# Later read-back of the DRAM block transposes in attention and mLSTM, and split F32R products for the mLSTM numerator

A Trainium2 kernel in Tile, reviewed for correctness before it was run.

## The reference

~~~python
import math
import jax
import jax.numpy as jnp
from jax import lax
import numpy as np
D_MODEL = 2048
BATCH = 1
SEQ = 256
DEPTH = 2
N_MIXERS = 2
ATT_HEADS = 16
ATT_HEAD_DIM = D_MODEL // ATT_HEADS
DILATED_PATTERNS = ((128, 1), (512, 4), (2048, 16))
ATT_BLOCK = 128
LSTM_HEADS = 4
LSTM_V_DIM = D_MODEL // LSTM_HEADS
LSTM_QK_DIM = LSTM_V_DIM // 2
LSTM_QK_WIDTH = LSTM_HEADS * LSTM_QK_DIM
LSTM_IN_WIDTH = 2 * LSTM_QK_WIDTH + 2 * D_MODEL + 2 * LSTM_HEADS
LSTM_CHUNK = 64
LSTM_CONV = 4
FFN_DIM = ((8 * D_MODEL // 3 + 255) // 256) * 256
FFN_CONV = 3
NORM_EPS = 1e-6
kernel_name = 'hybrid_dilated_attn_mlstm_convffn'
def rms_norm(x, g):
    xf = x.astype(jnp.float32)
    y = xf * lax.rsqrt(jnp.mean(xf * xf, axis=-1, keepdims=True) + NORM_EPS)
    return y * g.astype(jnp.float32)
def causal_dwconv(x, w, b):
    K = w.shape[0]
    S = x.shape[1]
    xp = jnp.pad(x, ((0, 0), (K - 1, 0), (0, 0)))
    y = b
    for j in range(K):
        y = y + w[j] * xp[:, j:j + S]
    return y
def dilated_branch(q, k, v, window, dil):
    B, H, S, hd = q.shape
    n_sub = -(-S // dil)
    nb = -(-n_sub // ATT_BLOCK)
    lp = nb * ATT_BLOCK
    pad = lp * dil - S
    def to_blocks(t):
        t = jnp.pad(t, ((0, 0), (0, 0), (0, pad), (0, 0)))
        t = t.reshape(B, H, lp, dil, hd).transpose(0, 1, 3, 2, 4)
        return t.reshape(B, H, dil, nb, ATT_BLOCK, hd)
    def with_prev(t):
        prev = jnp.pad(t[:, :, :, :-1], ((0, 0), (0, 0), (0, 0), (1, 0), (0, 0), (0, 0)))
        return jnp.concatenate([prev, t], axis=4)
    qb = to_blocks(q)
    kb = with_prev(to_blocks(k))
    vb = with_prev(to_blocks(v))
    s = jnp.einsum('bhrnid,bhrnjd->bhrnij', qb, kb)
    i = jnp.arange(ATT_BLOCK)[:, None]
    j = jnp.arange(2 * ATT_BLOCK)[None, :]
    dist = ATT_BLOCK + i - j
    band = (dist >= 0) & (dist <= window // dil)
    has_prev = (jnp.arange(nb) > 0)[:, None, None] | (j >= ATT_BLOCK)[None]
    valid = band[None] & has_prev
    s = jnp.where(valid, s, -jnp.inf)
    mx = jnp.max(s, axis=-1, keepdims=True)
    p = jnp.exp(s - mx)
    den = jnp.sum(p, axis=-1)
    o = jnp.einsum('bhrnij,bhrnjd->bhrnid', p, vb) / den[..., None]
    lse = mx[..., 0] + jnp.log(den)
    o = o.reshape(B, H, dil, lp, hd).transpose(0, 1, 3, 2, 4).reshape(B, H, lp * dil, hd)[:, :, :S]
    lse = lse.reshape(B, H, dil, lp).transpose(0, 1, 3, 2).reshape(B, H, lp * dil)[:, :, :S]
    return o, lse
def dilated_attention(x, norm_g, w_qkv, q_gain, k_gain, w_o):
    B, S, _ = x.shape
    h = rms_norm(x, norm_g).astype(x.dtype)
    z = (h @ w_qkv).reshape(B, S, 3, ATT_HEADS, ATT_HEAD_DIM)
    z = z.astype(jnp.float32).transpose(2, 0, 3, 1, 4)
    q = rms_norm(z[0], q_gain) * (ATT_HEAD_DIM ** -0.5)
    k = rms_norm(z[1], k_gain)
    v = z[2]
    outs = []
    lses = []
    for window, dil in DILATED_PATTERNS:
        o, l = dilated_branch(q, k, v, window, dil)
        outs.append(o)
        lses.append(l)
    wts = jax.nn.softmax(jnp.stack(lses), axis=0)
    o = jnp.einsum('gbhs,gbhsd->bshd', wts, jnp.stack(outs)).reshape(B, S, D_MODEL)
    return o.astype(x.dtype) @ w_o
def mlstm_mixer(x, norm_g, w_in, gate_bias, conv_w, conv_b, head_gain, w_out):
    B, S, _ = x.shape
    H, dk, dv, L = LSTM_HEADS, LSTM_QK_DIM, LSTM_V_DIM, LSTM_CHUNK
    QKW = LSTM_QK_WIDTH
    h = rms_norm(x, norm_g).astype(x.dtype)
    z = h @ w_in
    qk = jax.nn.silu(causal_dwconv(z[..., :2 * QKW], conv_w, conv_b)).astype(jnp.float32)
    q = qk[..., :QKW].reshape(B, S, H, dk).transpose(0, 2, 1, 3)
    k = qk[..., QKW:].reshape(B, S, H, dk).transpose(0, 2, 1, 3) * (dk ** -0.5)
    v = z[..., 2 * QKW:2 * QKW + D_MODEL].astype(jnp.float32).reshape(B, S, H, dv).transpose(0, 2, 1, 3)
    o_gate = jax.nn.sigmoid(z[..., 2 * QKW + D_MODEL:2 * QKW + 2 * D_MODEL].astype(jnp.float32))
    gates = (z[..., 2 * QKW + 2 * D_MODEL:].astype(jnp.float32) + gate_bias.astype(jnp.float32)).transpose(0, 2, 1)
    log_i = gates[:, :H]
    log_f = jax.nn.log_sigmoid(gates[:, H:])
    nc = S // L
    def chunks(t):
        return jnp.moveaxis(t.reshape((B, H, nc, L) + t.shape[3:]), 2, 0)
    causal = jnp.tril(jnp.ones((L, L), dtype=bool))
    def step(carry, inp):
        C, n, m = carry
        qc, kc, vc, lic, lfc = inp
        b = jnp.cumsum(lfc, axis=-1)
        D = jnp.where(causal, b[..., :, None] - b[..., None, :] + lic[..., None, :], -jnp.inf)
        g = b + m[..., None]
        m_t = jnp.maximum(g, jnp.max(D, axis=-1))
        P = jnp.exp(D - m_t[..., None])
        inter = jnp.exp(g - m_t)
        W = P * jnp.einsum('bhld,bhsd->bhls', qc, kc)
        num = inter[..., None] * jnp.einsum('bhld,bhde->bhle', qc, C) + jnp.einsum('bhls,bhse->bhle', W, vc)
        den = inter * jnp.einsum('bhld,bhd->bhl', qc, n) + jnp.sum(W, axis=-1)
        h_c = num / jnp.maximum(jnp.abs(den), jnp.exp(-m_t))[..., None]
        bL = b[..., -1]
        a = bL[..., None] - b + lic
        m_new = jnp.maximum(bL + m, jnp.max(a, axis=-1))
        decay = jnp.exp(bL + m - m_new)
        wts = jnp.exp(a - m_new[..., None])
        C_new = decay[..., None, None] * C + jnp.einsum('bhs,bhsd,bhse->bhde', wts, kc, vc)
        n_new = decay[..., None] * n + jnp.einsum('bhs,bhsd->bhd', wts, kc)
        return (C_new, n_new, m_new), h_c
    init = (jnp.zeros((B, H, dk, dv), jnp.float32), jnp.zeros((B, H, dk), jnp.float32), jnp.zeros((B, H), jnp.float32))
    _, hs = lax.scan(step, init, (chunks(q), chunks(k), chunks(v), chunks(log_i), chunks(log_f)))
    hs = jnp.moveaxis(hs, 0, 2).reshape(B, H, S, dv).transpose(0, 2, 1, 3)
    hs = rms_norm(hs, head_gain.reshape(H, dv)).reshape(B, S, D_MODEL) * o_gate
    return hs.astype(x.dtype) @ w_out
def conv_ffn(x, norm_g, w_up, conv_w, conv_b, w_down):
    h = rms_norm(x, norm_g).astype(x.dtype)
    u = causal_dwconv(h @ w_up, conv_w, conv_b)
    gate = u[..., :FFN_DIM]
    up = u[..., FFN_DIM:]
    return (jax.nn.silu(gate) * up) @ w_down
def setup_inputs(seed: int = 0) -> dict:
    key = jax.random.key(seed)
    ks = jax.random.split(key, 24)
    n_a = (DEPTH + 1) // 2
    n_b = DEPTH // 2
    res = (2 * DEPTH) ** -0.5
    f32 = jnp.float32
    def nrm(k, shape, scale):
        return scale * jax.random.normal(k, shape, f32)
    def gain(k, shape):
        return 1.0 + nrm(k, shape, 0.05)
    def conv_init(k, n, width, ch):
        ident = jnp.zeros((width, ch), f32).at[width - 1].set(1.0)
        return ident[None] + nrm(k, (n, width, ch), 0.3)
    x = jax.random.normal(ks[0], (BATCH, SEQ, D_MODEL), f32)
    lstm_gate_bias = jnp.concatenate([
        nrm(ks[8], (n_b, LSTM_HEADS), 0.1),
        jnp.linspace(3.0, 6.0, LSTM_HEADS, dtype=f32)[None] + nrm(ks[9], (n_b, LSTM_HEADS), 0.1)], axis=1)
    return {
        'x': x,
        'attn_norm': gain(ks[1], (n_a, D_MODEL)),
        'attn_w_qkv': nrm(ks[2], (n_a, D_MODEL, 3 * D_MODEL), D_MODEL ** -0.5),
        'attn_q_gain': gain(ks[3], (n_a, ATT_HEAD_DIM)),
        'attn_k_gain': gain(ks[4], (n_a, ATT_HEAD_DIM)),
        'attn_w_o': nrm(ks[5], (n_a, D_MODEL, D_MODEL), res * D_MODEL ** -0.5),
        'lstm_norm': gain(ks[6], (n_b, D_MODEL)),
        'lstm_w_in': nrm(ks[7], (n_b, D_MODEL, LSTM_IN_WIDTH), D_MODEL ** -0.5),
        'lstm_gate_bias': lstm_gate_bias,
        'lstm_conv_w': conv_init(ks[10], n_b, LSTM_CONV, 2 * LSTM_QK_WIDTH),
        'lstm_conv_b': nrm(ks[11], (n_b, 2 * LSTM_QK_WIDTH), 0.01),
        'lstm_head_gain': gain(ks[12], (n_b, D_MODEL)),
        'lstm_w_out': nrm(ks[13], (n_b, D_MODEL, D_MODEL), res * D_MODEL ** -0.5),
        'ffn_norm': gain(ks[14], (DEPTH, D_MODEL)),
        'ffn_w_up': nrm(ks[15], (DEPTH, D_MODEL, 2 * FFN_DIM), D_MODEL ** -0.5),
        'ffn_conv_w': conv_init(ks[16], DEPTH, FFN_CONV, 2 * FFN_DIM),
        'ffn_conv_b': nrm(ks[17], (DEPTH, 2 * FFN_DIM), 0.01),
        'ffn_w_down': nrm(ks[18], (DEPTH, FFN_DIM, D_MODEL), res * FFN_DIM ** -0.5),
    }
def reference(x, attn_norm, attn_w_qkv, attn_q_gain, attn_k_gain, attn_w_o,
              lstm_norm, lstm_w_in, lstm_gate_bias, lstm_conv_w, lstm_conv_b, lstm_head_gain, lstm_w_out,
              ffn_norm, ffn_w_up, ffn_conv_w, ffn_conv_b, ffn_w_down):
    for i in range(DEPTH):
        j = i // N_MIXERS
        if i % N_MIXERS == 0:
            x = x + dilated_attention(x, attn_norm[j], attn_w_qkv[j], attn_q_gain[j], attn_k_gain[j], attn_w_o[j])
        else:
            x = x + mlstm_mixer(x, lstm_norm[j], lstm_w_in[j], lstm_gate_bias[j], lstm_conv_w[j],
                                lstm_conv_b[j], lstm_head_gain[j], lstm_w_out[j])
        x = x + conv_ffn(x, ffn_norm[i], ffn_w_up[i], ffn_conv_w[i], ffn_conv_b[i], ffn_w_down[i])
    return x
_drawn_inputs = setup_inputs
def setup_inputs(seed=0):
    import zlib
    import numpy as np
    out = dict(_drawn_inputs(seed))
    spreads = {}
    factors = {'attn_norm': 5.086,
     'attn_q_gain': 8.0,
     'attn_k_gain': 8.0,
     'lstm_norm': 2.955,
     'lstm_conv_b': 200.0,
     'lstm_head_gain': 18.24,
     'ffn_conv_b': 8.0,
     'ffn_norm': 3.357}
    for name, (base, spread) in spreads.items():
        noise = np.random.default_rng([zlib.crc32(name.encode()), seed]).standard_normal(out[name].shape)
        drawn = base * np.exp(spread * noise) if base else spread * noise
        out[name] = jnp.asarray(drawn.astype(out[name].dtype))
    for name, factor in factors.items():
        out[name] = (out[name] * factor).astype(out[name].dtype)
    return out
~~~

## The kernel before

This version passed the check below.

~~~python
from contextlib import ExitStack
import numpy as np
import concourse.bass as bass
import concourse.tile as tile
from concourse import mybir
from concourse._compat import with_exitstack
F32 = mybir.dt.float32
F32R = mybir.dt.float32r
AF = mybir.ActivationFunctionType
ALU = mybir.AluOpType
AX = mybir.AxisListType
P = 128
S = 256
D = 2048
KT = D // P
NT = S // P
HEADS = 16
GRP = 4
LH = 4
FFN = 5632
FT = FFN // P
HALF = FT // 2
KH = HALF // 2
CUTS = (0, 6, 11, 17, 22)
EPS = 1e-6
NEG = -1e30
def _layout():
    at, n = {}, 0
    for name, w in (
        ("ident", 128), ("ones", 128), ("upper", 128), ("cnt", 384), ("neg", 384),
        ("g_ffn0", 16), ("g_lstm", 16), ("g_ffn1", 16),
        ("qk_gain", 2), ("gate_bias", 8), ("lconv", 16 * 5), ("fconv0", 88 * 4), ("fconv1", 88 * 4),
    ):
        at[name] = (n, n + w)
        n += w
    return at, n
SM, SMW = _layout()
def _constants():
    c = {}
    c["ident"] = np.eye(P, dtype=np.float32)
    c["ones"] = np.ones((P, P), np.float32)
    c["upper"] = np.triu(np.ones((P, P), np.float32))
    t = np.arange(S)[:, None]
    s = np.arange(S)[None, :]
    caus = t >= s
    cnt = (caus & (t - s <= 128)).astype(np.float32) + (caus & ((t - s) % 4 == 0)) + (caus & ((t - s) % 16 == 0))
    cnt = cnt.astype(np.float32)
    c["cnt"] = np.concatenate([cnt[:P, :P], cnt[P:, :]], axis=1)
    c["neg"] = np.where(c["cnt"] > 0, 0.0, NEG).astype(np.float32)
    m = np.where(s.T <= t.T, 0.0, NEG).astype(np.float32)
    negT = np.concatenate([m[:P, :], m[P:, P:]], axis=1)
    sel = np.zeros((P, LH, P), np.float32)
    for h in range(LH):
        sel[h, h, :] = -1.0
    return c, negT, sel.reshape(P, LH * P)
@with_exitstack
def hybrid_kernel(ctx: ExitStack, tc: tile.TileContext, x, small, negT, sel, g_attn, gain, w_qkv, w_o, w_gates, w_qk, w_vo,
                  w_out, w_up, w_down, out):
    nc = tc.nc
    PSUM = bass.MemoryType.PSUM
    const = ctx.enter_context(tc.tile_pool(name="const", bufs=1))
    wpool = ctx.enter_context(tc.tile_pool(name="wpool", bufs=2))
    work = ctx.enter_context(tc.tile_pool(name="work", bufs=2))
    psum = ctx.enter_context(tc.tile_pool(name="psum", bufs=4, space=PSUM))
    dram = ctx.enter_context(tc.tile_pool(name="dram", bufs=2, space=bass.MemoryType.DRAM))
    PART = 1024
    parts = []
    after = {}
    before = {}
    def unit(src, cols, fns):
        hold = {}
        for i, (n, f) in enumerate(zip(cols, fns)):
            parts.append((src, sum(cols), sum(cols[:i]), n, hold, f))
        return len(parts) - 1
    def load_split(in_parts, src, total, lo, n, hold, _):
        if lo == 0:
            hold["w"] = wpool.tile([P, 2048], F32, name="wst", tag="wst", bufs=4)
        if in_parts:
            nc.sync.dma_start(hold["w"][:, lo:lo + n], src[:, lo:lo + n])
        elif lo == 0:
            nc.sync.dma_start(hold["w"][:, :total], src)
        w = hold["w"][:, lo:lo + n]
        wh = wpool.tile([P, PART], F32R, name="wh", tag="wh", bufs=3)
        nc.scalar.activation(wh[:, :n], w, AF.Copy)
        wl = wpool.tile([P, PART], F32R, name="wl", tag="wl", bufs=3)
        nc.vector.tensor_tensor(wl[:, :n], w, wh[:, :n].bitcast(F32), op=ALU.subtract)
        return wh, wl
    def at(j, f):
        after.setdefault(j, []).append(f)
    xall = const.tile([P, KT, S], F32, name="xT")
    xT = [xall[:, k] for k in range(KT)]
    sm = const.tile([P, SMW], F32, name="sm")
    ga = const.tile([P, KT], F32, name="ga")
    def C(name):
        if name == "g_attn":
            return ga
        a, b = SM[name]
        return sm[:, a:b]
    ident = C("ident")
    ones = C("ones")
    def prep(k, gname):
        g = C(gname)[:, k:k + 1]
        xs = work.tile([P, 2 * S], F32R, name=f"xs{k}", tag=f"xs{k}", bufs=1)
        nc.scalar.activation(xs[:, :S], xT[k], AF.Copy, scale=g)
        nc.vector.scalar_tensor_tensor(xs[:, S:], xT[k], g, xs[:, :S].bitcast(F32),
                                       op0=ALU.mult, op1=ALU.subtract)
        return xs
    def square(k, first, sq_acc):
        if first:
            nc.scalar.activation(sq_acc, xT[k], AF.Square)
        else:
            sq = work.tile([P, S], F32, name="sq", tag="sq")
            nc.scalar.activation(sq, xT[k], AF.Square)
            nc.vector.tensor_tensor(sq_acc, sq_acc, sq, op=ALU.add)
    def inv_rms(dst, src, n):
        m = work.tile([P, 16], F32, name="ir", tag="ir")
        k = src.shape[-1]
        nc.vector.tensor_scalar(m[:, :k], src, 1.0 / n, EPS, op0=ALU.mult, op1=ALU.add)
        nc.gpsimd.tensor_tensor(dst, m[:, :k], mhalf[:, :k], op=ALU.pow)
    mhalf = const.tile([P, 16], F32, name="mhalf")
    nc.vector.memset(mhalf, -0.5)
    def col_factor(sq_acc):
        pss = psum.tile([P, 512], F32, name="pss", tag="m")
        for tt in range(NT):
            nc.tensor.matmul(pss[:, 2 * tt:2 * tt + 2], sq_acc[:, tt * P:(tt + 1) * P], ones[:, :2],
                             start=True, stop=True)
        col = work.tile([P, 4], F32, name="rcol", tag="rcol")
        inv_rms(col, pss[:, :4], D)
        st["col"] = col
    def row_factor():
        prow = psum.tile([P, 512], F32, name="prow", tag="m")
        for tt in range(NT):
            dg = work.tile([P, P], F32, name="dg", tag="dg")
            nc.vector.tensor_scalar(dg, ident, st["col"][:, 2 * tt:2 * tt + 1], None, op0=ALU.mult)
            nc.tensor.matmul(prow[:, tt * P:(tt + 1) * P], ones, dg, start=True, stop=True)
        r = work.tile([P, S], F32, name="rrow", tag="rrow", bufs=1)
        nc.scalar.activation(r, prow[:, :S], AF.Copy)
        st["row"] = r
    def mm_t(acc, wh, wl, base, ks, xs, first, last, turn=False):
        n = len(ks)
        def wide():
            for i, k in enumerate(ks):
                nc.tensor.matmul(acc, wh[:, (base + i) * P:(base + i + 1) * P], xs[k],
                                 start=first and i == 0, stop=last and i == n - 1)
        def narrow():
            for i, k in enumerate(ks):
                nc.tensor.matmul(acc[:, :S], wl[:, (base + i) * P:(base + i + 1) * P], xs[k][:, :S],
                                 start=False, stop=False)
        for step in ((narrow, wide) if last or turn else (wide, narrow)):
            step()
    def mm_b(accs, wh, wl, ks, xs, first, last, n=512):
        for xp, w in ((0, wh), (S, wh), (0, wl)):
            for i, k in enumerate(ks):
                for tt in range(NT):
                    nc.tensor.matmul(accs[tt], xs[k][:, xp + tt * P:xp + (tt + 1) * P], w[:, i * n:(i + 1) * n],
                                     start=first and xp == 0 and w is wh and i == 0,
                                     stop=last and w is wl and i == len(ks) - 1)
    def t_unit(src, ks, operand, post, split=None):
        ks = list(ks)
        cut = (len(ks) + 1) // 2
        hold = {}
        def mm(wh, wl, p):
            if p == 0:
                hold["a"] = acc_tile("acct")
            mine = ks[:cut] if p == 0 else ks[cut:]
            base = 0
            if split and split[0] in mine:
                base = mine.index(split[0])
                mm_t(hold["a"], wh, wl, 0, mine[:base], operand(), p == 0, False)
                split[1]()
            mm_t(hold["a"], wh, wl, base, mine[base:], operand(), p == 0 and base == 0, p == 1)
            if p == 1:
                post(hold["a"])
        return unit(src, (cut * P, (len(ks) - cut) * P),
                    [lambda wh, wl, p=p: mm(wh, wl, p) for p in range(2)])
    def acc_tile(name):
        return psum.tile([P, 512], F32, name=name, tag="acc")
    def add_halves(acc, name):
        t = work.tile([P, S], F32, name="ev", tag="ev")
        nc.scalar.activation(t, acc[:, S:], AF.Copy)
        z = work.tile([P, S], F32, name=name, tag="z", bufs=3)
        nc.vector.tensor_tensor(z, acc[:, :S], t, op=ALU.add)
        return z
    def residual(acc, k):
        nc.vector.tensor_tensor(xT[k], acc[:, :S], xT[k], op=ALU.add)
        nc.vector.tensor_tensor(xT[k], acc[:, S:], xT[k], op=ALU.add)
    def turn_blocks(srcs, tag, bufs):
        n = len(srcs)
        m = srcs[0].shape[-1] // P
        run = m * n * 32
        t = work.tile([P, 4, m, n, 32], F32, name="tb", tag=tag, bufs=bufs)
        for u, src in enumerate(srcs):
            nc.vector.transpose(t[:, :, :, u].rearrange("p j m r -> p m j r"),
                                src.rearrange("p (m j r) -> p m j r", m=m, j=4))
        d = dram.tile([4, 32, 4, run], F32, name=f"d{run}", tag=f"d{run}")
        for i in range(4):
            nc.gpsimd.dma_start(d[:, :, i].rearrange("j c x -> c j x"),
                                t[32 * i:32 * (i + 1)].rearrange("p j m n r -> p j (m n r)"))
        return d
    def fetch_blocks(d, dst):
        nc.gpsimd.dma_start(dst, d.rearrange("j c i x -> (j c) (i x)"))
    st = {}
    def start_attn():
        acc = work.tile([P, S], F32, name="sqacc", tag="sqacc", bufs=1)
        st["xs"] = []
        def stage(p):
            if p == 0:
                nc.scalar.dma_start(ga, g_attn)
            if p < 8:
                nc.sync.dma_start(xall[:, 2 * p:2 * p + 2], x[:, 2 * p:2 * p + 2, :])
            if p == 9:
                nc.sync.dma_start(sm, small)
        def operands(p):
            if p < 8:
                st["xs"] += [prep(k, "g_attn") for k in (2 * p, 2 * p + 1)]
            elif p < 12:
                for k in range(4 * p - 32, 4 * p - 28):
                    square(k, k == 0, acc)
        for p in range(12):
            before[p] = lambda p=p: (stage(p), operands(p))
        at(11, lambda: col_factor(acc))
    def b_chunk(src, xs_of, post):
        hold = {}
        def mm(wh, wl, q):
            if q == 0:
                hold["a"] = [acc_tile(f"accb{tt}") for tt in range(NT)]
            mm_b(hold["a"], wh, wl, (2 * q, 2 * q + 1), xs_of(), q == 0, q == 7)
            if q == 7:
                post(hold["a"])
        for q in range(4):
            j = unit(src[q], (1024, 1024), [lambda wh, wl, q=q, i=i: mm(wh, wl, 2 * q + i) for i in range(2)])
        return j
    qkT, PT, SMX = {}, {}, {}
    def qk_post(which, g):
        def post(accs):
            col = st["col"]
            ss = work.tile([P, 8], F32, name="ss", tag="ss")
            junk = work.tile([P, P], F32, name="junk", tag="junk")
            raw = work.tile([P, NT, 512], F32, name="raw", tag="tok", bufs=4)
            for tt in range(NT):
                r = col[:, 2 * tt:2 * tt + 1]
                nc.scalar.activation(raw[:, tt], accs[tt], AF.Copy, scale=r)
                for a in range(GRP):
                    nc.scalar.activation(junk, raw[:, tt, a * P:(a + 1) * P], AF.Square,
                                         accum_out=ss[:, tt * GRP + a:tt * GRP + a + 1])
            f = work.tile([P, 8], F32, name="qf", tag="qf")
            inv_rms(f, ss, P)
            if which == 0:
                nc.vector.tensor_scalar(f, f, float(P) ** -0.5, None, op0=ALU.mult)
            for tt in range(NT):
                for a in range(GRP):
                    z = raw[:, tt, a * P:(a + 1) * P]
                    nc.vector.tensor_scalar(z, z, f[:, tt * GRP + a:tt * GRP + a + 1], None, op0=ALU.mult)
            st["raw", which, g] = raw
        return post
    def qk_turn(which, g):
        raw = st.pop(("raw", which, g))
        d = turn_blocks([raw[:, tt] for tt in range(NT)], "tok", 4)
        t = work.tile([P, 1024], F32, name="td", tag="tok", bufs=4)
        fetch_blocks(d, t)
        st["td", which, g] = t
    def qk_take(which, g):
        v = st.pop(("td", which, g)).rearrange("p (i m r) -> p m i r", i=4, r=32)
        for a in range(0, GRP, 2):
            slot = ((0, 1, 20), (2, 3, 21))[which][(g * 2 + a // 2) % 3]
            t = work.tile([P, 512], F32, name=f"qkT{which}", tag=f"hid{slot}", bufs=1)
            nc.scalar.activation(t.rearrange("p (m i r) -> p m i r", m=4, i=4), v[:, 2 * a:2 * a + 4], AF.Copy,
                                 scale=C("qk_gain")[:, which:which + 1])
            for b in range(2):
                qkT[which, g * GRP + a + b] = t[:, b * S:(b + 1) * S]
    def scores(h):
        q, k = qkT.pop((0, h)), qkT.pop((1, h))
        ps = psum.tile([P, 512], F32, name="psc", tag="m")
        nc.tensor.matmul(ps[:, :P], q[:, :P], k[:, :P], start=True, stop=True)
        nc.tensor.matmul(ps[:, P:3 * P], q[:, P:], k, start=True, stop=True)
        sc = work.tile([P, 384], F32, name="sc", tag="z", bufs=3)
        nc.vector.tensor_tensor(sc, ps[:, :384], C("neg"), op=ALU.add)
        mx = work.tile([P, 4], F32, name="mx", tag="mx")
        den = work.tile([P, 4], F32, name="den", tag="den")
        e = work.tile([P, 384], F32, name="e", tag="y", bufs=3)
        p = work.tile([P, 384], F32, name="p", tag="sg", bufs=4)
        for tt, sl in ((0, slice(0, P)), (1, slice(P, 3 * P))):
            nc.vector.tensor_reduce(mx[:, tt:tt + 1], sc[:, sl], axis=AX.X, op=ALU.max)
        nc.vector.tensor_scalar(mx[:, 2:4], mx[:, 0:2], -1.0, None, op0=ALU.mult)
        for tt, sl in ((0, slice(0, P)), (1, slice(P, 3 * P))):
            nc.scalar.activation(e[:, sl], sc[:, sl], AF.Exp, bias=mx[:, 2 + tt:3 + tt])
            nc.vector.scalar_tensor_tensor(p[:, sl], e[:, sl], 1.0, C("cnt")[:, sl], op0=ALU.mult,
                                           op1=ALU.mult, accum_out=den[:, tt:tt + 1])
        nc.vector.reciprocal(den[:, 2:4], den[:, 0:2])
        for tt, sl in ((0, slice(0, P)), (1, slice(P, 3 * P))):
            nc.vector.tensor_scalar(p[:, sl], p[:, sl], den[:, 2 + tt:3 + tt], None, op0=ALU.mult)
        SMX[h] = p
    def p_turn(h):
        d = turn_blocks([SMX.pop(h)], "y", 3)
        t = work.tile([P, 384], F32, name=f"PT{h}", tag=f"hid{h + 4}", bufs=1)
        fetch_blocks(d, t)
        PT[h] = t.rearrange("p (i b r) -> p b i r", i=4, r=32)
    def v_post(g):
        def post(accs):
            v = work.tile([P, NT, 512], F32, name="vsb", tag="tok", bufs=4)
            for tt in range(NT):
                r = st["col"][:, 2 * tt:2 * tt + 1]
                if tt == 0:
                    nc.scalar.activation(v[:, tt], accs[tt], AF.Copy, scale=r)
                else:
                    nc.vector.tensor_scalar(v[:, tt], accs[tt], r, None, op0=ALU.mult)
            st["v", g] = v
        return post
    def hid_tile(k):
        return work.tile([P, 2 * S], F32R, name=f"hid{k}", tag=f"hid{k}", bufs=1)
    def pv(h):
        v = st["v", h // GRP]
        a = (h % GRP) * P
        t = PT.pop(h)
        po = psum.tile([P, 512], F32, name="po", tag="m")
        nc.tensor.matmul(po[:, :P], v[:, 0, a:a + P], t[:, 0], start=True, stop=True)
        nc.tensor.matmul(po[:, P:S], v[:, 0, a:a + P], t[:, 1], start=True, stop=False)
        nc.tensor.matmul(po[:, P:S], v[:, 1, a:a + P], t[:, 2], start=False, stop=True)
        o = hid_tile(h)
        nc.scalar.activation(o[:, :S], po[:, :S], AF.Copy)
        nc.vector.tensor_tensor(o[:, S:], po[:, :S], o[:, :S].bitcast(F32), op=ALU.subtract)
        HID[h] = o
    HID = {}
    def attn_units():
        for c in range(8):
            g, which = c // 2, c % 2
            post = qk_post(which, g)
            if c == 0:
                j = b_chunk([w_qkv[c, q] for q in range(4)], lambda: st["xs"], lambda accs: st.update(first=accs))
                at(12, lambda post=post: post(st.pop("first")))
                at(j + 8, lambda: qk_turn(0, 0))
                at(j + 13, lambda: qk_take(0, 0))
            else:
                j = b_chunk([w_qkv[c, q] for q in range(4)], lambda: st["xs"], post)
                at(j + 4, lambda which=which, g=g: qk_turn(which, g))
                at(j + 9, lambda which=which, g=g: qk_take(which, g))
            if which == 1:
                for a in range(GRP):
                    at(j + 10 + 2 * a, lambda h=g * GRP + a: scores(h))
                    at(j + 14 + 2 * a, lambda h=g * GRP + a: p_turn(h))
        for g in range(4):
            j = b_chunk([w_qkv[8 + g, q] for q in range(4)], lambda: st["xs"], v_post(g))
            if g < 3:
                for a in range(GRP):
                    at(j + 2 + a, lambda h=g * GRP + a: pv(h))
    def out_units(w, split_at, late, done):
        for n in range(KT):
            def post(acc, n=n):
                residual(acc, n)
                done(n)
            t_unit(w[n], range(KT), lambda: HID, post, (split_at, late) if n == 0 else None)
    def next_prep(gname, row, tag):
        def done(n):
            if n == 0:
                st["sq"] = work.tile([P, S], F32, name="sqacc", tag="sqacc", bufs=1)
                st["nxs"] = []
            st["nxs"].append(prep(n, gname))
            square(n, n == 0, st["sq"])
            if n == KT - 1:
                st["xs"] = st["nxs"]
        return done
    waiting = []
    def staged(first, post):
        if first:
            col_factor(st["sq"])
            waiting.append(post)
            return
        if waiting:
            row_factor()
            waiting.pop()()
        post()
    def conv_evac(acc, name, cname, idx, taps):
        z = add_halves(acc, name + "z")
        nc.vector.tensor_tensor(z, z, st["row"], op=ALU.mult)
        y = work.tile([P, S], F32, name=name + "y", tag="y", bufs=3)
        c = C(cname)
        b = idx * (taps + 1)
        nc.scalar.activation(y, z, AF.Identity, bias=c[:, b + taps:b + taps + 1],
                             scale=c[:, b + taps - 1:b + taps])
        for d in range(1, taps):
            w = c[:, b + taps - 1 - d:b + taps - d]
            nc.vector.scalar_tensor_tensor(y[:, d:], z[:, :S - d], w, y[:, d:], op0=ALU.mult, op1=ALU.add)
        return y
    def ffn_units(layer, done):
        fc = f"fconv{layer}"
        for half in range(2):
            for i in range(HALF):
                for s in range(2):
                    def post(acc, i=i, s=s, half=half):
                        y = conv_evac(acc, "gu"[s], fc, 2 * (half * HALF + i) + s, 3)
                        if s == 0:
                            g = work.tile([P, S], F32, name="sg", tag="sg", bufs=4)
                            nc.scalar.activation(g, y, AF.Silu)
                            st["sg"] = g
                        else:
                            pr = work.tile([P, S], F32, name="pr", tag="pr")
                            nc.vector.tensor_tensor(pr, st["sg"], y, op=ALU.mult)
                            o = hid_tile(i)
                            nc.scalar.activation(o[:, :S], pr, AF.Copy)
                            nc.vector.tensor_tensor(o[:, S:], pr, o[:, :S].bitcast(F32), op=ALU.subtract)
                            HID[i] = o
                    t_unit(w_up[layer, half * HALF + i, s], range(KT), lambda: st["xs"],
                           lambda acc, post=post, f=not (half or i or s): staged(f, lambda: post(acc)))
            for n in range(KT):
                hold = {}
                def mm(wh, wl, p, n=n, half=half, hold=hold):
                    if p == 0:
                        hold["a"] = acc_tile("acct")
                    ks = range(CUTS[p], CUTS[p + 1])
                    mm_t(hold["a"], wh, wl, 0, ks, HID, p == 0, p == 3, p == 1)
                    if p == 3:
                        residual(hold["a"], n)
                        if half == 1:
                            done(n)
                for q in range(2):
                    cols = [(CUTS[2 * q + i + 1] - CUTS[2 * q + i]) * P for i in range(2)]
                    unit(w_down[layer, half, n, q], cols,
                         [lambda wh, wl, p=2 * q + i, mm=mm: mm(wh, wl, p) for i in range(2)])
    LQ, LW, LV = {}, {}, {}
    def gates():
        wst = work.tile([P, KT, 8], F32, name="gw", tag="gw", bufs=1)
        nc.sync.dma_start(wst, w_gates)
        w = work.tile([P, KT, 16], F32R, name="gws", tag="gws", bufs=1)
        nc.scalar.activation(w[:, :, :8], wst, AF.Copy)
        nc.vector.tensor_tensor(w[:, :, 8:], wst, w[:, :, :8].bitcast(F32), op=ALU.subtract)
        st["gw"] = w
    def gate_product():
        xs = st["xs"]
        pg = psum.tile([P, 512], F32, name="pg", tag="m")
        for k in range(KT):
            nc.tensor.matmul(pg[:16], st["gw"][:, k], xs[k], start=k == 0, stop=k == KT - 1)
        st["sel"] = work.tile([P, LH * P], F32R, name="sel", tag="hid21", bufs=1)
        nc.gpsimd.dma_start(st["sel"], sel)
        st["negT"] = work.tile([P, 384], F32, name="negT", tag="hid20", bufs=1)
        nc.sync.dma_start(st["negT"], negT)
        g = work.tile([16, 2, S], F32, name="gT", tag="hid15", bufs=1)
        nc.scalar.activation(g.rearrange("p a b -> p (a b)"), pg[:16], AF.Copy)
        st["gT"] = g
    def gate_logs():
        pt = psum.tile([P, 512], F32, name="pgt", tag="m")
        for tt in range(NT):
            for a in range(2):
                c = (2 * tt + a) * 16
                nc.tensor.transpose(pt[:, c:c + 16], st["gT"][:, a, tt * P:(tt + 1) * P], ident[:16, :16])
        g = work.tile([P, NT, 8], F32, name="gg", tag="gg", bufs=1)
        nc.vector.tensor_reduce(g, pt[:, :64].rearrange("p (t a c) -> p t c a", t=NT, a=4), axis=AX.X, op=ALU.add)
        for tt in range(NT):
            nc.vector.scalar_tensor_tensor(g[:, tt], g[:, tt], st["col"][:, 2 * tt:2 * tt + 1], C("gate_bias"),
                                           op0=ALU.mult, op1=ALU.add)
        li, fp = g[:, :, 0:LH], g[:, :, LH:]
        lf = work.tile([P, NT, LH], F32, name="lf", tag="lf", bufs=1)
        t = work.tile([P, NT, LH], F32, name="lt", tag="lt", bufs=1)
        nc.scalar.activation(t, fp, AF.Abs)
        nc.scalar.activation(t, t, AF.Exp, scale=-1.0)
        nc.scalar.activation(t, t, AF.Ln, bias=ones[:, 0:1])
        nc.vector.tensor_scalar(lf, fp, 0.0, None, op0=ALU.min)
        nc.vector.tensor_tensor(lf, lf, t, op=ALU.subtract)
        st["gl"] = li, lf
    def gate_sums():
        li, lf = st["gl"]
        pf = psum.tile([P, 512], F32, name="pf", tag="m")
        up = C("upper")
        nc.tensor.matmul(pf[:, 0:4], up, lf[:, 0], start=True, stop=True)
        nc.tensor.matmul(pf[:, 4:8], ones, lf[:, 0], start=True, stop=False)
        nc.tensor.matmul(pf[:, 4:8], up, lf[:, 1], start=False, stop=True)
        F = work.tile([P, NT, LH], F32, name="Fc", tag="Fc", bufs=1)
        nc.vector.tensor_copy(F, pf[:, :8].rearrange("p (a b) -> p a b", a=NT))
        c = work.tile([P, NT, LH], F32, name="cc", tag="cc", bufs=1)
        nc.vector.tensor_tensor(c, li, F, op=ALU.subtract)
        st["gF"] = F, c
    def gate_max():
        F, c = st["gF"]
        pc = psum.tile([P, 512], F32, name="pc", tag="m")
        for tt in range(NT):
            nc.tensor.transpose(pc[:LH, tt * P:(tt + 1) * P], c[:, tt], ident)
        ab = [work.tile([LH, S], F32, name=f"cm{i}", tag=("hid14", "hid11")[i], bufs=1) for i in range(2)]
        nc.vector.tensor_scalar(ab[0], pc[:LH, :S], 0.0, None, op0=ALU.max)
        d, cur = 1, 0
        while d < S:
            a, b = ab[cur], ab[1 - cur]
            nc.vector.tensor_copy(b[:, :d], a[:, :d])
            nc.vector.tensor_tensor(b[:, d:], a[:, d:], a[:, :S - d], op=ALU.max)
            cur, d = 1 - cur, 2 * d
        st["gM"] = ab[cur]
    def gate_split():
        M = st["gM"]
        m2 = work.tile([LH, 2, S], F32R, name="m2", tag="hid15", bufs=1)
        nc.scalar.activation(m2[:, 0], M, AF.Copy)
        nc.vector.tensor_tensor(m2[:, 1], M, m2[:, 0].bitcast(F32), op=ALU.subtract)
        st["m2"] = m2
    def gate_weights(h):
        (F, c), M, m2 = st["gF"], st["gM"], st["m2"]
        pm = psum.tile([P, 512], F32, name="pm", tag="m")
        for i in range(2):
            nc.tensor.matmul(pm[:, :S], st["sel"][:LH, h * P:(h + 1) * P], m2[:, i], start=i == 0, stop=i == 1)
        ar = work.tile([P, 384], F32, name=f"ar{h}", tag=f"hid{16 + h}", bufs=1)
        nc.vector.tensor_tensor(ar[:, :S], pm[:, :S], st["negT"][:, :S], op=ALU.add)
        nc.vector.tensor_tensor(ar[:, S:], pm[:, P:S], st["negT"][:, S:], op=ALU.add)
        for tt, sl in ((0, slice(0, S)), (1, slice(S, 384))):
            nc.scalar.activation(ar[:, sl], ar[:, sl], AF.Exp, bias=c[:, tt, h:h + 1])
        st.setdefault("E", []).append(ar)
        if h < LH - 1:
            return
        pmc = psum.tile([P, 512], F32, name="pmc", tag="m")
        for tt in range(NT):
            nc.tensor.transpose(pmc[:, tt * LH:(tt + 1) * LH], M[:, tt * P:(tt + 1) * P], ident[:LH, :LH])
        en = work.tile([P, NT, LH], F32, name="en", tag="en", bufs=1)
        nc.vector.tensor_tensor(en, pmc[:, :8].rearrange("p (a b) -> p a b", a=NT), F, op=ALU.add)
        nc.scalar.activation(en, en, AF.Exp, scale=-1.0)
        st["en"] = en
    def lstm_w(h):
        ps = psum.tile([P, 512], F32, name="pls", tag="m")
        for i in range(2):
            q, k = LQ[0, h, i], LQ[1, h, i]
            nc.tensor.matmul(ps[:, :S], k[:, :P], q, start=i == 0, stop=i == 1)
        for i in range(2):
            q, k = LQ[0, h, i], LQ[1, h, i]
            nc.tensor.matmul(ps[:, S:384], k[:, P:], q[:, P:], start=i == 0, stop=i == 1)
        w = st["E"][h]
        nc.vector.scalar_tensor_tensor(w, ps[:, :384], 1.0 / 16.0, w, op0=ALU.mult, op1=ALU.mult)
        LW[h] = w
        gb = work.tile([P, 512], F32, name="gainb", tag="gainb")
        nc.sync.dma_start(gb, bass.AP(tensor=gain.tensor, offset=gain.offset + h * 512, ap=[[0, P], [1, 512]]))
        st["gain", h] = gb
    def lstm_num(h):
        w, v = LW[h], LV[h]
        pd = psum.tile([P, 512], F32, name="pd", tag="m")
        pn = [psum.tile([P, 512], F32, name=f"pn{tt}", tag="m") for tt in range(NT)]
        blk = {(0, 0): w[:, :P], (0, 1): w[:, P:S], (1, 1): w[:, S:384]}
        for tt in range(NT):
            for s in range(tt + 1):
                nc.tensor.matmul(pn[tt], blk[s, tt], v[:, s], start=s == 0, stop=s == tt)
                nc.tensor.matmul(pd[:, 2 * tt:2 * tt + 2], blk[s, tt], ones[:, :2], start=s == 0, stop=s == tt)
        num = work.tile([P, NT, 512], F32, name="num", tag="tok", bufs=4)
        ss = work.tile([P, 2], F32, name="lss", tag="lss")
        dn = work.tile([P, 4], F32, name="ldn", tag="ldn")
        for tt in range(NT):
            nc.scalar.activation(num[:, tt], pn[tt], AF.Square, accum_out=ss[:, tt:tt + 1])
            nc.scalar.activation(num[:, tt], pn[tt], AF.Copy)
        d4 = pd[:, :4].rearrange("p (a b) -> p a b", b=2)
        dd = dn.rearrange("p (a b) -> p a b", b=2)
        nc.scalar.activation(dd, d4, AF.Abs)
        nc.vector.tensor_tensor(dn[:, 0:2], dd[:, :, 0], st["en"][:, :, h], op=ALU.max)
        nc.vector.reciprocal(dn[:, 2:4], dn[:, 0:2])
        nc.vector.tensor_tensor(ss, ss, dn[:, 2:4], op=ALU.mult)
        nc.vector.tensor_tensor(ss, ss, dn[:, 2:4], op=ALU.mult)
        f = work.tile([P, 2], F32, name="lf2", tag="lf2")
        inv_rms(f, ss, 512)
        nc.vector.tensor_tensor(f, f, dn[:, 2:4], op=ALU.mult)
        for tt in range(NT):
            nc.vector.scalar_tensor_tensor(num[:, tt], num[:, tt], f[:, tt:tt + 1],
                                           st["gain", h], op0=ALU.mult, op1=ALU.mult)
        st["num", h] = num
    def lv_post(h):
        def post(accs):
            v = work.tile([P, NT, 512], F32, name="vsb", tag="tok", bufs=4)
            for tt in range(NT):
                r = st["col"][:, 2 * tt:2 * tt + 1]
                if tt == 0:
                    nc.scalar.activation(v[:, tt], accs[tt], AF.Copy, scale=r)
                else:
                    nc.vector.tensor_scalar(v[:, tt], accs[tt], r, None, op0=ALU.mult)
            LV[h] = v
        return post
    def lo_post(h):
        def post(accs):
            o = work.tile([P, NT, 512], F32, name="osb", tag="tok", bufs=4)
            num = st["num", h]
            for tt in range(NT):
                nc.scalar.activation(o[:, tt], accs[tt], AF.Sigmoid, scale=st["col"][:, 2 * tt:2 * tt + 1])
                nc.vector.tensor_tensor(o[:, tt], o[:, tt], num[:, tt], op=ALU.mult)
            st["hs", h] = o
        return post
    def hs_transpose(h):
        o = st.pop(("hs", h))
        for a in range(4):
            pt = psum.tile([P, 512], F32, name="pth", tag="m")
            for tt in range(NT):
                nc.tensor.transpose(pt[:, tt * P:(tt + 1) * P], o[:, tt, a * P:(a + 1) * P], ident)
            t = hid_tile(4 * h + a)
            nc.scalar.activation(t[:, :S], pt[:, :S], AF.Copy)
            nc.vector.tensor_tensor(t[:, S:], pt[:, :S], t[:, :S].bitcast(F32), op=ALU.subtract)
            HID[4 * h + a] = t
    def hs_turn(h):
        o = st.pop(("hs", h))
        d = turn_blocks([o[:, tt] for tt in range(NT)], "tok", 4)
        t = work.tile([P, 1024], F32, name="td", tag="tok", bufs=4)
        fetch_blocks(d, t)
        st["td", h] = t
    def hs_take(h):
        v = st.pop(("td", h)).rearrange("p (i a t r) -> p a t i r", i=4, a=4, r=32)
        for a in range(4):
            t = hid_tile(4 * h + a)
            hi = t[:, :S].rearrange("p (t i r) -> p t i r", t=NT, i=4)
            nc.scalar.activation(hi, v[:, a], AF.Copy)
            nc.vector.tensor_tensor(t[:, S:].rearrange("p (t i r) -> p t i r", t=NT, i=4), v[:, a], hi.bitcast(F32),
                                    op=ALU.subtract)
            HID[4 * h + a] = t
    def lstm_units():
        for n in range(KT):
            which, h, i = n // 8, (n % 8) // 2, n % 2
            def post(acc, n=n, which=which, h=h, i=i):
                y = conv_evac(acc, "g", "lconv", n, 4)
                t = work.tile([P, S], F32, name=f"lq{n}", tag=f"hid{4 * h + 2 * which + i}", bufs=1)
                nc.scalar.activation(t, y, AF.Silu)
                LQ[which, h, i] = t
            side = {0: gate_product, 2: gate_logs, 4: gate_sums, 6: gate_max, 8: gate_split,
                    **{9 + h: lambda h=h: gate_weights(h) for h in range(LH)}}.get(n)
            def finish(acc, post=post, n=n, side=side):
                staged(n == 0, lambda: post(acc))
                if side:
                    side()
            t_unit(w_qk[n], range(KT), lambda: st["xs"], finish)
        for h in range(LH):
            j = b_chunk([w_vo[h, 0, q] for q in range(4)], lambda: st["xs"], lv_post(h))
            at(j - 5, lambda h=h: lstm_w(h))
            at(j + 2, lambda h=h: lstm_num(h))
            j = b_chunk([w_vo[h, 1, q] for q in range(4)], lambda: st["xs"], lo_post(h))
            if h < LH - 1:
                at(j + 2, lambda h=h: hs_turn(h))
                at(j + 7, lambda h=h: hs_take(h))
    zr = work.tile([P, 512], F32R, name="zr", tag="pr")
    nc.vector.memset(zr.bitcast(F32), 0.0)
    pz = psum.tile([P, 512], F32, name="pz", tag="m")
    for _ in range(16):
        nc.tensor.matmul(pz, zr[:, :P], zr, start=True, stop=True)
    attn_units()
    out_units(w_o, 12, lambda: [pv(h) for h in range(12, 16)], next_prep("g_ffn0", True, "a"))
    ffn_units(0, next_prep("g_lstm", True, "b"))
    lstm_units()
    out_units(w_out, 12, lambda: hs_transpose(3), next_prep("g_ffn1", True, "c"))
    def store(n):
        nc.scalar.dma_start(out[:, n, :], xT[n])
    ffn_units(1, store)
    start_attn()
    before[40] = gates
    AHEAD = 2
    ready = {}
    for j in range(len(parts) + AHEAD):
        if j < len(parts):
            before.get(j, lambda: None)()
            ready[j] = load_split(j < 4, *parts[j])
        i = j - AHEAD
        if i >= 0:
            for f in after.get(i, []):
                f()
            parts[i][-1](*ready.pop(i))
def _tiles(w, kts, n):
    K, N = w.shape
    a = w.reshape(K // (kts * P), kts, P, N // n, n)
    return np.ascontiguousarray(a.transpose(3, 0, 2, 1, 4)).reshape(N // n, K // (kts * P), P, kts * n)
def kernel(**inputs):
    import concourse.bacc as _bacc
    from concourse.bass_utils import run_bass_kernel_spmd as _run
    I = {k: np.asarray(v) for k, v in inputs.items()}
    def chan(v):
        return v.reshape(-1, P).T
    small = np.empty((P, SMW), np.float32)
    def put(name, a):
        lo, hi = SM[name]
        small[:, lo:hi] = a
    consts, negT, sel = _constants()
    for name, a in consts.items():
        put(name, a)
    put("g_ffn0", chan(I["ffn_norm"][0]))
    put("g_ffn1", chan(I["ffn_norm"][1]))
    put("g_lstm", chan(I["lstm_norm"][0]))
    put("qk_gain", np.stack([I["attn_q_gain"][0], I["attn_k_gain"][0]], axis=1))
    put("gate_bias", np.broadcast_to(I["lstm_gate_bias"][0], (P, 8)))
    lc = np.concatenate([I["lstm_conv_w"][0], I["lstm_conv_b"][0][None]], axis=0)
    put("lconv", lc.reshape(5, 16, P).transpose(2, 1, 0).reshape(P, -1))
    for layer in range(2):
        fc = np.concatenate([I["ffn_conv_w"][layer], I["ffn_conv_b"][layer][None]], axis=0)
        put(f"fconv{layer}", fc.reshape(4, 2, FT, P).transpose(3, 2, 1, 0).reshape(P, -1))
    w_qkv = I["attn_w_qkv"][0]
    order = [c for g in range(4) for c in (g, 4 + g)] + [8 + g for g in range(4)]
    w_qkv = _tiles(w_qkv, 4, 512)[order]
    w_in = I["lstm_w_in"][0]
    qk = _tiles(w_in[:, :2048], KT, P)[:, 0]
    vo = _tiles(w_in[:, 2048:6144], 4, 512).reshape(2, LH, 4, P, 2048).transpose(1, 0, 2, 3, 4)
    up = np.stack([_tiles(w, KT, P)[:, 0].reshape(2, FT, P, 2048).transpose(1, 0, 2, 3) for w in I["ffn_w_up"]])
    down = np.stack([_tiles(w, KH, P).reshape(KT, 2, 2, P, KH * P).transpose(1, 0, 2, 3, 4) for w in I["ffn_w_down"]])
    arrays = {
        "x": np.ascontiguousarray(I["x"][0].T.reshape(KT, P, S).transpose(1, 0, 2)),
        "small": small,
        "negT": negT,
        "sel": sel,
        "g_attn": np.ascontiguousarray(chan(I["attn_norm"][0])),
        "gain": np.ascontiguousarray(I["lstm_head_gain"][0]),
        "w_qkv": np.ascontiguousarray(w_qkv),
        "w_o": _tiles(I["attn_w_o"][0], KT, P)[:, 0],
        "w_gates": np.ascontiguousarray(w_in[:, 6144:].reshape(KT, P, 8).transpose(1, 0, 2)),
        "w_qk": qk,
        "w_vo": np.ascontiguousarray(vo),
        "w_out": _tiles(I["lstm_w_out"][0], KT, P)[:, 0],
        "w_up": np.ascontiguousarray(up),
        "w_down": np.ascontiguousarray(down),
    }
    nc = _bacc.Bacc("TRN2", target_bir_lowering=False, num_devices=1)
    args = {}
    feed = {}
    for name, a in arrays.items():
        feed[f"in_{name}"] = np.ascontiguousarray(a)
        args[name] = nc.dram_tensor(f"in_{name}", a.shape, F32, kind="ExternalInput").ap()
    args["out"] = nc.dram_tensor("out_0", (P, KT, S), F32, kind="ExternalOutput").ap()
    with tile.TileContext(nc) as tc:
        hybrid_kernel(tc, **args)
    r = _run(nc, [feed], core_ids=[0])
    o = r.results[0]["out_0"]
    return np.ascontiguousarray(np.asarray(o).transpose(1, 0, 2).reshape(D, S).T).reshape(1, S, D)
~~~

## The change

The change gives the transposes that go through DRAM more time between `qk_turn` or `hs_turn` and the matching take, and moves `scores` and `p_turn` later, in the first three head groups by the same four parts as `qk_take`. For the last head group the scores are spaced one part apart, so that the probabilities are still ready for the output projection. In the mLSTM, the weights and V are each split into an F32R high and low part, and the numerator is formed from three F32R products in place of a full F32 matmul. The denominator keeps the F32 weights.

~~~diff
--- before.py
+++ after.py
@@ -328,17 +328,18 @@
             if c == 0:
                 j = b_chunk([w_qkv[c, q] for q in range(4)], lambda: st["xs"], lambda accs: st.update(first=accs))
                 at(12, lambda post=post: post(st.pop("first")))
                 at(j + 8, lambda: qk_turn(0, 0))
-                at(j + 13, lambda: qk_take(0, 0))
+                at(j + 17, lambda: qk_take(0, 0))
             else:
                 j = b_chunk([w_qkv[c, q] for q in range(4)], lambda: st["xs"], post)
                 at(j + 4, lambda which=which, g=g: qk_turn(which, g))
-                at(j + 9, lambda which=which, g=g: qk_take(which, g))
+                at(j + 13, lambda which=which, g=g: qk_take(which, g))
             if which == 1:
+                step = 2 if g < 3 else 1
                 for a in range(GRP):
-                    at(j + 10 + 2 * a, lambda h=g * GRP + a: scores(h))
-                    at(j + 14 + 2 * a, lambda h=g * GRP + a: p_turn(h))
+                    at(j + 14 + step * a, lambda h=g * GRP + a: scores(h))
+                    at(j + 18 + step * a, lambda h=g * GRP + a: p_turn(h))
         for g in range(4):
             j = b_chunk([w_qkv[8 + g, q] for q in range(4)], lambda: st["xs"], v_post(g))
             if g < 3:
                 for a in range(GRP):
@@ -517,21 +518,29 @@
             q, k = LQ[0, h, i], LQ[1, h, i]
             nc.tensor.matmul(ps[:, S:384], k[:, P:], q[:, P:], start=i == 0, stop=i == 1)
         w = st["E"][h]
         nc.vector.scalar_tensor_tensor(w, ps[:, :384], 1.0 / 16.0, w, op0=ALU.mult, op1=ALU.mult)
-        LW[h] = w
+        hi = work.tile([P, 384], F32R, name="lwh", tag="z", bufs=3)
+        nc.scalar.activation(hi, w, AF.Copy)
+        lo = work.tile([P, 384], F32R, name="lwl", tag="y", bufs=3)
+        nc.vector.tensor_tensor(lo, w, hi.bitcast(F32), op=ALU.subtract)
+        LW[h] = w, hi, lo
         gb = work.tile([P, 512], F32, name="gainb", tag="gainb")
         nc.sync.dma_start(gb, bass.AP(tensor=gain.tensor, offset=gain.offset + h * 512, ap=[[0, P], [1, 512]]))
         st["gain", h] = gb
     def lstm_num(h):
-        w, v = LW[h], LV[h]
+        (w, wh, wl), (vh, vl) = LW[h], LV[h]
         pd = psum.tile([P, 512], F32, name="pd", tag="m")
         pn = [psum.tile([P, 512], F32, name=f"pn{tt}", tag="m") for tt in range(NT)]
-        blk = {(0, 0): w[:, :P], (0, 1): w[:, P:S], (1, 1): w[:, S:384]}
+        blk = {(0, 0): slice(0, P), (0, 1): slice(P, S), (1, 1): slice(S, 384)}
         for tt in range(NT):
             for s in range(tt + 1):
-                nc.tensor.matmul(pn[tt], blk[s, tt], v[:, s], start=s == 0, stop=s == tt)
-                nc.tensor.matmul(pd[:, 2 * tt:2 * tt + 2], blk[s, tt], ones[:, :2], start=s == 0, stop=s == tt)
+                b = blk[s, tt]
+                for i, (a, v) in enumerate(((wh, vh), (wh, vl), (wl, vh))):
+                    nc.tensor.matmul(pn[tt], a[:, b], v[:, s], start=s == 0 and i == 0, stop=s == tt and i == 2)
+        for tt in range(NT):
+            for s in range(tt + 1):
+                nc.tensor.matmul(pd[:, 2 * tt:2 * tt + 2], w[:, blk[s, tt]], ones[:, :2], start=s == 0, stop=s == tt)
         num = work.tile([P, NT, 512], F32, name="num", tag="tok", bufs=4)
         ss = work.tile([P, 2], F32, name="lss", tag="lss")
         dn = work.tile([P, 4], F32, name="ldn", tag="ldn")
         for tt in range(NT):
@@ -552,16 +561,15 @@
                                            st["gain", h], op0=ALU.mult, op1=ALU.mult)
         st["num", h] = num
     def lv_post(h):
         def post(accs):
-            v = work.tile([P, NT, 512], F32, name="vsb", tag="tok", bufs=4)
+            hi, lo = [work.tile([P, NT, 512], F32R, name=n, tag="tok", bufs=4) for n in ("vh", "vl")]
             for tt in range(NT):
                 r = st["col"][:, 2 * tt:2 * tt + 1]
-                if tt == 0:
-                    nc.scalar.activation(v[:, tt], accs[tt], AF.Copy, scale=r)
-                else:
-                    nc.vector.tensor_scalar(v[:, tt], accs[tt], r, None, op0=ALU.mult)
-            LV[h] = v
+                nc.scalar.activation(hi[:, tt], accs[tt], AF.Copy, scale=r)
+                nc.vector.scalar_tensor_tensor(lo[:, tt], accs[tt], r, hi[:, tt].bitcast(F32),
+                                               op0=ALU.mult, op1=ALU.subtract)
+            LV[h] = hi, lo
         return post
     def lo_post(h):
         def post(accs):
             o = work.tile([P, NT, 512], F32, name="osb", tag="tok", bufs=4)
@@ -617,9 +625,9 @@
             at(j + 2, lambda h=h: lstm_num(h))
             j = b_chunk([w_vo[h, 1, q] for q in range(4)], lambda: st["xs"], lo_post(h))
             if h < LH - 1:
                 at(j + 2, lambda h=h: hs_turn(h))
-                at(j + 7, lambda h=h: hs_take(h))
+                at(j + 10, lambda h=h: hs_take(h))
     zr = work.tile([P, 512], F32R, name="zr", tag="pr")
     nc.vector.memset(zr.bitcast(F32), 0.0)
     pz = psum.tile([P, 512], F32, name="pz", tag="m")
     for _ in range(16):
~~~

## The check

The check is the build for the chip, then a run in the instruction-level simulator with its race detector on. The run must end, and the outputs must be finite and agree with the reference within bounds. The ways it can end:

A. it passes
B. a data race: two accesses to the same memory (SBUF, PSUM or DRAM) that nothing orders, a PSUM bank conflict among them
C. a semaphore race: a wait that different increments can meet, or an increment or clear that is not ordered with a wait and can change what the wait sees
D. deadlock or hang: instructions wait on each other for ever, whether the build finds the cycle, the simulator stops, or the run times out
E. NaN or inf turns up in an output or on the way
F. wrong values: finite, but they differ from the reference by more than the check allows
G. a read of memory that was never written or still holds another tile's data, or an access out of bounds
H. the build refuses the kernel: no space, an operand or instruction that the hardware rules do not allow, or a check of the builder such as low-precision accumulation
I. the chip stops the program with an error

## The review, before the run

**Part numbers.** `attn_units` runs first, so chunk c holds parts 8c to 8c+7 and `b_chunk` returns j = 8c+7. The V chunks start at part 64, so V group 0 returns j = 71. The output units start at part 96. For c ≥ 1, turns fall at 8c+11 and takes now at 8c+20. Scores of groups 0 to 2 fall at 16g+29+2a, and those of group 3 at 77 to 80.

**`tok`, four slots, attention.** At each turn the live tiles are the previous `td`, the current `raw` and the new `tb`, which is three. `raw2` at part 23 joins `td0` and `td1`, again three. Safe.

**`hid0..3`, `hid20` and `hid21`, one slot each.** These hold q and k, each tile covering two heads, and tile u shares its slot with u+3. `qk_take(0, g)` at 16g+20 follows the last score of group g−1 at 16g+19. `qk_take(1, g)` at 16g+28 precedes the first score of its own group. Within q and k the rotation holds.

The tags `hid0..3` also hold attention outputs, through `o = hid_tile(h)` in `pv`. `pv(0..3)` are registered with `at(j + 2 + a, ...)` at j = 71, so they run at parts 73, 74, 75 and 76. The last k take is c = 7, j = 63, `at(j + 13, ...)`, which is part 76. It used to be `j + 9`, part 72, ahead of every `pv`.

For which = 1, g = 3, a = 0 the slot index is (3·2+0) % 3 = 0, so the tag is `hid2`. The code's write order on `hid2` is therefore:
- the k tile of heads 6 and 7;
- the output of `pv(2)` at part 75;
- the k tile of heads 12 and 13 at part 76.

`HID[2]` is read by every output unit, so its slot is not released until the matmuls of n = 15 have run. Output unit 0 calls `pv(12..15)` in its `late` hook. `pv(12)` needs `PT[12]`, hence `p_turn(12)`, hence `scores(12)`, hence the k tile that is waiting for `hid2`. That is a closed cycle.

Reordering other ready work does not help, because tiles of one tag get their first write in code order.

The other three tags do not close a cycle. On `hid0` and `hid1`, `pv(0)` and `pv(1)` precede the scores that free the q tiles, but those tiles are written at part 68. The matmuls in `scores` can therefore run and release them. The old version had this mild inversion and passed. On `hid3` the take is registered before `pv(3)` in the list for part 76, so the order is right.

**`sg`, `z`, `y`.** Group 3 holds four `p` tiles before the first `p_turn` at 81, and `sg` has four slots. The new `lwh` and `lwl` are 384 wide, like `sc` and `e`, and one pair lives at a time, from `lstm_w(h)` to `lstm_num(h)`. Safe.

**`tok` in the mLSTM.** `td`, `vh`, `vl` and `num` could meet, which is four. `hs_take(h)` is also registered before `lstm_num(h+1)` on the same part, so three are live. The last `hs_take`, h = 2, falls at offset 57 from the first V part, before the output units at 64. Safe.

**PSUM.** `pn[tt]` starts at s = 0, i = 0 and stops at s = tt, i = 2, alone in its bank. The `pd` groups run one after the other. `lstm_num` holds three of four `m` banks. Safe.

**Operands and dtypes.** The F32R rounding goes through ACT Copy and a DVE subtract with a bitcast, the pattern of `load_split`. The `lo` instruction has one PSUM tensor. Both matmul operands are F32R.

**Numerics.** Only the wl·vl product is dropped, as elsewhere in the kernel.

**Races.** There are no manual semaphores. Tile orders the accesses.

Least trust: `hid2` at parts 75 and 76.

A 3%, B 1%, C 0.5%, D 92%, E 0.5%, F 1%, G 1%, H 1%, I 0%

Forecast: D

## The result

The version deadlocked.

~~~text
DeadlockException: Deadlock detected!
Tile gainb_12476 (needed by I-12477, InstDMACopy from kernel.py::528) is waiting for a slot of tag 'gainb' (without tag= or offset=, a tile's tag is its name) of pool 'work' (bufs=2); all of that tag's slots are held by gainb_11778, gainb_12121.
Tile hid0_2143 (needed by I-2144, InstActivation from kernel.py::320) is waiting for a slot of tag 'hid0' (without tag= or offset=, a tile's tag is its name) of pool 'work' (bufs=1); all of that tag's slots are held by qkT0_2028.
Tile hid1_2168 (needed by I-2169, InstActivation from kernel.py::320) is waiting for a slot of tag 'hid1' (without tag= or offset=, a tile's tag is its name) of pool 'work' (bufs=1); all of that tag's slots are held by qkT0_2030.
Tile qkT1_2212 (needed by I-2213, InstActivation from kernel.py::267) is waiting for a slot of tag 'hid2' of pool 'work' (bufs=1); all of that tag's slots are held by hid2_2191.
Tile hid3_2220 (needed by I-2221, InstActivation from kernel.py::320) is waiting for a slot of tag 'hid3' (without tag= or offset=, a tile's tag is its name) of pool 'work' (bufs=1); all of that tag's slots are held by qkT1_2214.
Tile wh_2761 (needed by I-2762, InstActivation from kernel.py::84) is waiting for a slot of tag 'wh' (without tag= or offset=, a tile's tag is its name) of pool 'wpool' (bufs=3); all of that tag's slots are held by wh_2703, wh_2719, wh_2740.
Tile wst_2969 (needed by I-2970, InstDMACopy from kernel.py::81) is waiting for a slot of tag 'wst' (without tag= or offset=, a tile's tag is its name) of pool 'wpool' (bufs=4); all of that tag's slots are held by wst_2738, wst_2816, wst_2867, wst_2918.
If the tiles on a line above must be live at the same time, raise bufs= for their tag or give some of them another tag.
  line 714, in kernel: with tile.TileContext(nc) as tc:
~~~

## The repair

A later version passed the same check. Against the failing version:

~~~diff
--- before.py
+++ after.py
@@ -262,7 +262,7 @@
     def qk_take(which, g):
         v = st.pop(("td", which, g)).rearrange("p (i m r) -> p m i r", i=4, r=32)
         for a in range(0, GRP, 2):
-            slot = ((0, 1, 20), (2, 3, 21))[which][(g * 2 + a // 2) % 3]
+            slot = ((0, 1, 20), (2, 3, 21))[which][(g * 2 + a // 2) % 3] if g < 3 else 16 + 2 * which + a // 2
             t = work.tile([P, 512], F32, name=f"qkT{which}", tag=f"hid{slot}", bufs=1)
             nc.scalar.activation(t.rearrange("p (m i r) -> p m i r", m=4, i=4), v[:, 2 * a:2 * a + 4], AF.Copy,
                                  scale=C("qk_gain")[:, which:which + 1])
~~~

## Why

**Lines at fault.** The k tiles of the last head group were taken later, by `at(j + 13, lambda which=which, g=g: qk_take(which, g))`, while the slot table in `qk_take` stayed as it was. That table gives k the tags `hid2`, `hid3` and `hid21`. `pv` writes its outputs into `hid0` to `hid15`, so also into `hid2` and `hid3`, through `o = hid_tile(h)`, and each tag has `bufs=1`.

**Order in code.** Chunk 7 ends at part 63, so `qk_take(1, 3)` moves from part 72 to part 76. V group 0 ends at part 71, and `at(j + 2 + a, ...)` puts `pv(0)` to `pv(3)` at parts 73 to 76. The list for part 76 holds the take before `pv(3)`, because the chunk loop registers first. First writes therefore come as `pv(0)`, `pv(1)`, `pv(2)`, then k of heads 12 and 13 on `hid2` (slot index 6 % 3 = 0), then k of heads 14 and 15 on `hid3`, then `pv(3)`. The tool's numbers rise in that order: `hid0_2143`, `hid1_2168`, `hid2_2191`, `qkT1_2212`, `qkT1_2214`, `hid3_2220`.

**The cycle.**
- `hid2_2191` comes first in code and holds `hid2`. The later `qkT1_2212` waits for it.
- `HID[2]` is read by all 16 output units, so its slot comes free only after the last of them.
- The output units need `scores(12)` to have run. Unit 0 calls `pv(12)`, which needs `PT[12]`, `p_turn(12)` and `scores(12)`. By a second route unit 0 reads `HID[0]`. That tile is `hid0_2143`, which waits for `qkT0_2028`, the q tile of heads 12 and 13.
- `scores(12)`, at part 77, reads `qkT1_2212`. That closes the loop.

**The other lines of the message.** `hid1_2168` waits for `qkT0_2030` and `hid3_2220` for `qkT1_2214`. These are the earlier-written q and k tiles of heads 14 and 15. Both are released by `scores(14)` and `scores(15)`, whose `psc` tiles follow that of `scores(12)` in tag `m`, so they are stuck behind it. The `wh` and `wst` waits are weight loads backed up behind stalled consumers. `gainb_12476` waits for two earlier gain tiles whose mLSTM readers lie downstream. The tags `wh`, `wst` and `gainb` are not touched by the repair, and the repaired version passes.

**Why the version before passed.** The k take at part 72 came ahead of every `pv`. On `hid2` the k tile was the holder and `pv(2)` the waiter, and `scores(12)` and `scores(13)` could run and release it.

**The repair.** The slot expression gains `if g < 3 else 16 + 2 * which + a // 2`. Group 3's q tiles move to `hid16` and `hid17`, its k tiles to `hid18` and `hid19`. Before part 68 nothing uses those tags. Their next users are `PT12` to `PT15`, written by `p_turn` at parts 81 to 84, after `scores(12)` to `scores(15)` at parts 77 to 80.

The last q or k tiles left on `hid0` to `hid3` belong to heads 9 and below. `scores(9)` runs at part 63, before `pv(0)` at part 73. The inversion is gone, so this is a cure and not a silenced check.

The F32R split of the mLSTM numerator, `lv_post`, and the later `hs_take` stand unchanged in the passing version. They have nothing to do with the fault.

**Not settled.** Whether moving only the k tile of heads 12 and 13 off `hid2` would be enough is not run. The three other waits would then be like the old version's mild inversion, but the spacing of the scores has changed. The evidence also does not show which trips the listed `wh` and `wst` tiles belong to.

## On a chip

The build stops with the exception, so no program reaches the chip. The cycle itself is real, because with these tags and this write order no engine could free `hid2`. By the Trainium skill's page "Debugging Trainium Hangs", an unsatisfiable set of dependencies is one cause of a hang there; a chip run of this version is not run.

## The review in hindsight

The review named the cause and the letter. The deciding step was to put parts on both users of one tag: "which is part 76. It used to be `j + 9`, part 72, ahead of every `pv`." It then asked what releases `HID[2]` and followed that back to `scores(12)`.

It has one real flaw. Of `hid0` and `hid1` it says: "The matmuls in `scores` can therefore run and release them." In this version they cannot, because `scores(12)` needs the k tile that waits for `hid2`. The scores after it queue behind it in tag `m`. The tool lists `hid0`, `hid1` and `hid3` as waiting too.

The review thereby missed the shorter way round. Output unit 0 stalls at its first half on `HID[0]`, before it reaches the `late` hook. Reading the two operands popped in `scores`, `q, k = qkT.pop((0, h)), qkT.pop((1, h))`, against the k tile just found stuck would have shown this.

## What to carry to other kernels

When a stage is moved later in a software schedule, list every tag its tiles use and every other function that writes that tag, and put part numbers on all first writes before and after the move. With a one-slot tag shared by a short-lived input and a long-lived output, check which of the two is written first. If the output now comes first, ask what releases it, and whether that release needs the input. Here the inversion was removed by moving the input to a free tag whose next user is written after the input's last reader.
